# A change to a kernel

A Trainium2 kernel in raw Bass. Each change is traced through the code before it is run; then its result is given, and at the end why.

## The inputs

From the reference program:

~~~python
D_MODEL = 1024
BATCH = 1
SEQ = 512
DEPTH = 2
GRID_W = 64
CTX_LEN = 256
N_MIXERS = 2
N_GLA_LAYERS = (DEPTH + 1) // 2
N_MLA_LAYERS = DEPTH // 2
EPS = 1e-6
GLA_HEADS = 4
GLA_DK = D_MODEL // 2 // GLA_HEADS
GLA_DV = D_MODEL // GLA_HEADS
GLA_GATE_RANK = 16
GLA_GATE_NORMALIZER = 16.0
GLA_CHUNK = 64
GLA_IN = 2 * GLA_HEADS * GLA_DK + 2 * GLA_HEADS * GLA_DV
MLA_HEADS = 8
MLA_NOPE = 128
MLA_ROPE = 64
MLA_QK = MLA_NOPE + MLA_ROPE
MLA_V = 128
MLA_Q_RANK = 384
MLA_KV_RANK = 256
MLA_DOWN = MLA_Q_RANK + MLA_KV_RANK + MLA_ROPE
ROPE_THETA = 10000.0
ROPE_FREQS = MLA_ROPE // 4
Q_BLOCK = 128
D_FF = 2816
CONV_W = 3
CHUNK = 64
HEAD_DIM = 64
H_A = 8
LEFT_CHUNKS = 8
REL_MAX = 256
H_B = 4
H_C = 8
H_IDX = 4
D_IDX = 64
TOPK_MAX = 256
H_X = 4
MEM_LEN = 256
D_FF_2 = -(-8 * D_MODEL // (3 * 256)) * 256
QB = 128
W_A = H_A * HEAD_DIM
W_B = H_B * 2 * HEAD_DIM
W_C = H_C * HEAD_DIM
N_IN = 3 * W_A + 3 * W_B + 3 * W_C + H_IDX * D_IDX + D_IDX + H_IDX + 3 * D_MODEL
def setup_inputs(seed=0):
    out = dict(first_inputs(seed))
    for name, value in second_inputs(seed + 1).items():
        if name != "x":
            out[name + "_2"] = value
    return out
def setup_inputs(seed=0):
    import zlib
    import numpy as np
    out = dict(_drawn_inputs(seed))
    spreads = {}
    factors = {'gla_gate_b': 3.245,
     'gla_out_norm': 3.416,
     'mla_q_lora_norm': 8.0,
     'mla_kv_lora_norm': 3.79,
     'mla_q_norm': 8.0,
     'mla_k_norm': 8.0,
     'ffn_conv_b': 3.058,
     'norm_cross_2': 6.989,
     'mem_norm_2': 4.821}
    for name, (base, spread) in spreads.items():
        noise = np.random.default_rng([zlib.crc32(name.encode()), seed]).standard_normal(out[name].shape)
        drawn = base * np.exp(spread * noise) if base else spread * noise
        out[name] = __import__('jax').numpy.asarray(drawn.astype(out[name].dtype))
    for name, factor in factors.items():
        out[name] = (out[name] * factor).astype(out[name].dtype)
    return out
~~~

## The kernel

This version passes the check below. Parts that the changes do not touch are left out, as marked.

~~~python
import math
from contextlib import ExitStack
import numpy as np
import concourse.bass as bass
from concourse import mybir
F32 = mybir.dt.float32
F32R = mybir.dt.float32r
ALU = mybir.AluOpType
ACT = mybir.ActivationFunctionType
AXX = mybir.AxisListType.X
P = 128
D = 1024
DT = D // P
CTX, SEQ = 256, 512
# ... lines 15 to 23 left out
GLA_H, GLA_DK, GLA_DV, GLA_C = 4, 128, 256, 64
# ... lines 25 to 27 left out
HD = 64
# ... lines 29 to 32 left out
STAGE = 14756
# ... lines 34 to 47 left out
def shape_constants():
# ... lines 49 to 54 left out
    for name, half in (("perm_axial", 16), ("perm_half", 32)):
        first = (i // half) % 2 == 0
# ... lines 57 to 78 left out
        self.at = {}
        self.bank = {}
        self.chunk = {}
def build(nc, io, counts):
    known = counts.known
    ctx = ExitStack()
    with ctx:
# ... lines 86 to 96 left out
        eps = sb("eps", [P, 1])
# ... lines 98 to 103 left out
        HALF = DT * TOK
        WHOLE = 2 * HALF + STAGE
        shared = sb("shared", [P, WHOLE])
        base = nc.lookup_mloc(shared).addr
        def overlay(name, shape, dtype, at_word):
            return nc.alloc_sbuf_tensor_at(name, shape, dtype, offset=base + 4 * at_word)
# ... lines 110 to 126 left out
        def mat(name):
            return mats[:, MATS.index(name), :]
# ... lines 129 to 146 left out
        pe_done = ctx.enter_context(nc.semaphore("pe_done"))
        act_done = ctx.enter_context(nc.semaphore("act_done"))
        dve_done = ctx.enter_context(nc.semaphore("dve_done"))
# ... lines 150 to 158 left out
        def mark(e, *keys):
            counts.n[e] = counts.n.get(e, 0) + 1
            for k in keys:
                counts.at.setdefault(k, {})[e] = counts.n[e]
            return 1
        def at(key, e=None):
            if known is None:
                return 1
            if e is None:
                (n,) = known.at[key].values()
                return n
            return known.at[key].get(e, 0)
# ... lines 171 to 191 left out
        def piece(key, parts, split=False):
            plan.append((key, parts, split))
        def pieces(key, w, a, b, split=False, width=256):
            for i, c0 in enumerate(range(a, b, width)):
                piece((key, i), [(0, cols(w, c0, min(c0 + width, b)))], split)
        def weights_list():
# ... lines 198 to 214 left out
            def ffn(tag, up, down, extra):
# ... lines 216 to 220 left out
                def downs(g):
                    rows = down[128 * group(g)[0]:128 * (group(g)[-1] + 1), :]
# ... lines 223 to 272 left out
        for i, (key, parts, split) in enumerate(plan):
# ... lines 274 to 303 left out
        def slot_rest_dve(key):
            hi, lo = slot_parts(key)
# ... lines 306 to 331 left out
        def split_weights(key, half=None):
# ... lines 333 to 359 left out
        def take(key, bank=None):
            if bank is None:
                bank = turn[0] % 6
                turn[0] += 1
            counts.bank[key] = bank
            if bank_user[bank] is not None:
                if by_act := at(("free", bank_user[bank]), "act"):
                    nc.tensor.wait_ge(act_done, by_act)
                if by_dve := at(("free", bank_user[bank]), "dve"):
                    nc.tensor.wait_ge(dve_done, by_dve)
            bank_user[bank] = key
            return ps[:, bank, :]
        def bank_of(key):
            return ps[:, known.bank[key] if known else 0, :]
# ... lines 374 to 386 left out
        def norm_pe(items, bank=None):
            for key, src, sq, dst, mean, gains, shifts, r in items:
                n = src[0].shape[-1]
                k = src[0].shape[0]
                out = take(("ms", key), bank)[0:k, 0:n]
                for i in range(len(src)):
                    nc.tensor.wait_ge(act_done, at(("sq", key, i)))
                    m = nc.tensor.matmul(out, mean[0:k, 0:k], sq[i], start=(i == 0), stop=(i == len(src) - 1))
                m.then_inc(pe_done, mark("pe", ("ms", key)))
# ... lines 396 to 407 left out
        def squares_act(item):
            key, src, sq = item[0:3]
            for i in range(len(src)):
                nc.scalar.activation(sq[i], src[i], ACT.Square).then_inc(act_done, mark("act", ("sq", key, i)))
        def rstd_act(items, j, shift=True):
            key, src, sq, dst, mean, gains, shifts, r = items[j]
# ... lines 414 to 418 left out
            nc.scalar.wait_ge(pe_done, at(("ms", key)))
            nc.scalar.activation(r, bank_of(("ms", key))[0:k, 0:n], ACT.Ln, bias=eps[0:k, :]).then_inc(act_done, mark("act", ("ln", key), ("free", ("ms", key))))
            nc.scalar.wait_ge(act_done, at(("ln", key)))
            nc.scalar.activation(r, r, ACT.Exp, scale=-0.5).then_inc(act_done, mark("act", ("rstd", key)))
# ... lines 423 to 426 left out
        def shift_act(key, dst, shifts):
            if shifts is None:
                return
            for i in range(len(dst)):
                nc.scalar.wait_ge(dve_done, at(("scaled", key, i)))
                nc.scalar.activation(dst[i], dst[i], ACT.Identity, bias=shifts[i]).then_inc(act_done, mark("act", ("normed", key)))
        def norm_dve(items):
            for key, src, sq, dst, mean, gains, shifts, r in items:
                nc.vector.wait_ge(act_done, at(("rstd", key)))
                for i in range(len(src)):
                    m = nc.vector.scalar_tensor_tensor(dst[i], src[i], gains[i], r, ALU.mult, ALU.mult)
                    m.then_inc(dve_done, mark("dve", ("scaled", key, i), *([("normed", key)] if shifts is None else [])))
# ... lines 439 to 486 left out
        def square_act(spec, i):
            key, groups, gains, shifts = spec
# ... lines 489 to 498 left out
        def square_sum_dve(spec, i):
            if i < 0 or not summed_squares(spec)[i] or raw(spec):
                return
            key, groups, gains, shifts = spec
# ... lines 503 to 513 left out
        def raw_act(spec, n):
            key, groups, gains, shifts = spec
            nc.scalar.wait_ge(dve_done, at(("res", key, n, CTX)))
            nc.scalar.activation(MH[:, n, :], X[:, n, CTX:TOK], ACT.Identity, scale=gains(n, 0)).then_inc(
                act_done, mark("act", ("raw_high", key, n)))
        def raw_dve(spec, n):
            key, groups, gains, shifts = spec
            nc.vector.wait_ge(act_done, at(("raw_high", key, n)))
            nc.vector.scalar_tensor_tensor(ML[:, n, :], X[:, n, CTX:TOK], gains(n, 0), MH[:, n, :].bitcast(F32),
                                           ALU.mult, ALU.subtract).then_inc(dve_done, mark("dve", ("raw_low", key, n)))
# ... lines 524 to 537 left out
        def raw_scaled_dve(spec, dst, out, done):
            nc.vector.wait_ge(pe_done, at(out))
            nc.vector.tensor_tensor(dst, bank_of(out), norm_buffers(spec)[1][:, CTX:TOK], ALU.mult).then_inc(
                dve_done, mark("dve", ("free", out), done))
        def mean_pe(spec, i):
            key, groups, gains, shifts = spec
# ... lines 544 to 551 left out
            for t0, tn in token_parts(spec, u0, un):
                bank = 7 if t0 == groups[-1][0] else 6
                first = min(j for j in range(len(tiles)) if (t0, tn) in token_parts(spec, *tiles[j][1:]) and own_product(spec, j))
# ... lines 555 to 559 left out
        def hr_act(spec, t0, tn):
# ... lines 561 to 563 left out
            nc.scalar.activation(r, bank_of(("hms", key, t0))[:, 0:tn], ACT.Ln, bias=eps[:, :]).then_inc(
                act_done, mark("act", ("hln", key, t0), ("free", ("hms", key, t0))))
            nc.scalar.wait_ge(act_done, at(("hln", key, t0)))
            nc.scalar.activation(r, r, ACT.Exp, scale=-0.5).then_inc(act_done, mark("act", ("hr", key, t0)))
        def hnorm_act(spec, between=lambda i: None):
            key, groups, gains, shifts = spec
            if raw(spec):
                split_act(after(first_piece(spec)))
            for t0, tn in reversed(groups):
                hr_act(spec, t0, tn)
                for i, (k, u0, un) in enumerate(norm_tiles(groups)):
                    if u0 == t0:
# ... lines 576 to 578 left out
                        nc.scalar.activation(hs(k, t0, tn, groups is MAIN)[0], norm_buffers(spec)[0][:, i % 3, 0:tn], ACT.Identity,
                                             bias=shifts(k, 0 if t0 else 1) if shifts else 0.0).then_inc(
# ... lines 581 to 588 left out
        def hnorm_dve(spec, between=lambda i: None):
            key, groups, gains, shifts = spec
# ... lines 591 to 627 left out
        def first_mms3(spec, tiles):
            key, groups, gains, shifts = spec
# ... lines 630 to 656 left out
        def ada_pe(l, c, bank=None):
# ... lines 658 to 666 left out
        def ada_turn_pe(l, c, bank=None):
# ... lines 668 to 672 left out
        def ada_act(l, c):
# ... lines 674 to 677 left out
            nc.scalar.copy(ada_rows[:, c % 2, 0:P], bank_of(("ada", l, c))[:, 0:P]).then_inc(
# ... lines 679 to 694 left out
        def residual_pe(key, act_in, groups, spec, chunks=None, passes=None):
# ... lines 696 to 730 left out
        def residual_dve(key, groups, g, spec, early=()):
# ... lines 732 to 781 left out
        def stage_load(key, pairs):
            for dst, src in pairs:
                nc.gpsimd.dma_start(dst, src).then_inc(stage_loaded, 16)
# ... lines 785 to 789 left out
        def start_act():
# ... lines 791 to 796 left out
            for (key, src, sq, *_rest) in norms["n0"]:
                for k in range(DT):
                    nc.scalar.activation(sq[k], src[k], ACT.Square).then_inc(act_done, mark("act", ("sq", key, k)))
# ... lines 800 to 816 left out
        def input_round_act(part, ks):
            key, src, sq, dst, mean, gains, shifts, r = norms["n0"][part]
            for k in ks:
                nc.scalar.wait_ge(dve_done, at(("mod", 0, k // 4)))
                nc.scalar.wait_ge(dve_done, at(("scaled", key, k)))
                nc.scalar.activation(input_high(part, k), dst[k], ACT.Identity, bias=shifts[k]).then_inc(
                    act_done, mark("act", ("in_rounded", part, k)))
        def input_rest_dve(part, ks):
            key, src, sq, dst, mean, gains, shifts, r = norms["n0"][part]
            for k in ks:
                nc.vector.wait_ge(act_done, at(("in_rounded", part, k)))
                nc.vector.scalar_tensor_tensor(input_low(part, k), dst[k], shifts[k], input_high(part, k).bitcast(F32),
                                               ALU.add, ALU.subtract).then_inc(dve_done, mark("dve", ("in_split", part, k)))
# ... lines 830 to 833 left out
        def gate_w1_rest_dve():
            b = gla_buf()
            nc.vector.wait_ge(act_done, at(("w1_rounded",)))
            nc.vector.tensor_tensor(b["w1_lo"], b["w1"], b["w1_hi"].bitcast(F32), ALU.subtract).then_inc(
                dve_done, mark("dve", ("w1_split",)))
        def first_means_pe(part):
            key, src, sq, dst, mean, gains, shifts, r = part
            out = take(("ms", key))[:, 0:r.shape[1]]
            nc.tensor.wait_ge(dve_done, at(("sq_sum", key)))
            for k in (5, 6, 7):
                nc.tensor.wait_ge(act_done, at(("sq", key, k)))
                m = nc.tensor.matmul(out, mean, sq[k], start=(k == 5), stop=(k == 7))
            m.then_inc(pe_done, mark("pe", ("ms", key)))
# ... lines 847 to 856 left out
        def start_dve():
            nc.vector.memset(eps[:, :], EPS).then_inc(dve_done, mark("dve", ("eps",)))
# ... lines 859 to 862 left out
            for key, src, sq, *_rest in (ctx_part, main_part):
                for k in range(1, 6):
                    nc.vector.wait_ge(act_done, at(("sq", key, k)))
                    if k > 1:
                        nc.vector.wait_ge(dve_done, at(("sq_sum", key, k - 1)))
                    nc.vector.tensor_tensor(sq[k], sq[k], sq[k - 1], ALU.add).then_inc(
# ... lines 869 to 928 left out
        def gla_z_act():
            for t0, tn in reversed(ALL):
                nc.scalar.wait_ge(pe_done, at(("z", t0)))
                nc.scalar.copy(gb["z"][0:48, t0:t0 + tn], bank_of(("z", t0))[0:48, 0:tn]).then_inc(
# ... lines 933 to 997 left out
        def proj_act(h, what, i):
# ... lines 999 to 1002 left out
            elif what in ("q", "k"):
# ... lines 1004 to 1009 left out
                nc.scalar.activation(buf[:, t0:t0 + tn], bank_of((what, h, t0))[:, 0:tn], ACT.Identity,
                                     scale=GLA_DK ** -0.5 if what == "q" else 1.0).then_inc(
                                         act_done, mark("act", (what + "s", h), ("free", (what, h, t0))))
            elif what == "abs":
                t0, tn = ALL[i]
                for d in range(2):
# ... lines 1016 to 1018 left out
                    nc.scalar.activation(gb["E", d][:, t0:t0 + tn], bank_of(("g", h, d, t0))[:, 0:tn], ACT.Abs,
                                         bias=v("gate_b", 4 * d + h)).then_inc(
                                             act_done, mark("act", ("abs", h, d), ("abs_part", h, i), ("free", ("g", h, d, t0))))
            elif what == "soft":
                E = gb["E", i]
                nc.scalar.wait_ge(act_done, at(("abs", h, i)))
                nc.scalar.activation(E, E, ACT.Exp, scale=-1.0).then_inc(act_done, mark("act", ("eabs", h, i)))
                nc.scalar.wait_ge(act_done, at(("eabs", h, i)))
                nc.scalar.activation(E, E, ACT.Ln, bias=1.0).then_inc(act_done, mark("act", ("softplus", h, i)))
            elif what == "E1":
                nc.scalar.wait_ge(dve_done, at(("B", h, i)))
                nc.scalar.activation(gb["E", i], gb["B", i, p], ACT.Exp, scale=1.0 / GATE_NORM).then_inc(
                    act_done, mark("act", ("E1", h, i)))
            elif what == "E2":
                nc.scalar.wait_ge(dve_done, at(("QD", h, i)))
                nc.scalar.activation(gb["E", i], gb["B", i, p], ACT.Exp, scale=-1.0 / GATE_NORM).then_inc(
                    act_done, mark("act", ("E2", h, i)))
            elif what == "E3":
                nc.scalar.wait_ge(dve_done, at(("rest", h, i)))
                nc.scalar.activation(gb["E", i], gb["E", i], ACT.Exp, scale=1.0 / GATE_NORM).then_inc(
                    act_done, mark("act", ("E3", h, i)))
            elif what == "v":
# ... lines 1041 to 1043 left out
                nc.scalar.copy(gb["V", p][:, i, :], bank_of(("v", h, i))[:, 0:256]).then_inc(
# ... lines 1045 to 1047 left out
            else:
                for half in range(2):
                    nc.scalar.wait_ge(pe_done, at(("kt", h, i, half)))
                    nc.scalar.copy(gb["KT", i, p][:, 3 * half:3 * half + 3, :],
                                   bank_of(("kt", h, i, half))[:, 0:384].rearrange("p (t c) -> p t c", c=P)).then_inc(
# ... lines 1053 to 1056 left out
        def proj_dve(h, what, i):
# ... lines 1058 to 1071 left out
            elif what == "B":
# ... lines 1073 to 1075 left out
                nc.vector.tensor_tensor(G, G, E, ALU.subtract).then_inc(dve_done, mark("dve", ("G", h, i)))
# ... lines 1077 to 1084 left out
            elif what == "KI":
# ... lines 1086 to 1091 left out
                nc.vector.tensor_tensor(chunks(E), bl, chunks(B), ALU.subtract).then_inc(dve_done, mark("dve", ("rest", h, i)))
# ... lines 1093 to 1136 left out
        def mask_gla_dve(h, s):
            for d in range(2):
# ... lines 1139 to 1143 left out
                nc.vector.tensor_tensor(gb["A", d][:, s % 2, :], bank_of(("a", h, s))[:, 128 * d:128 * d + 128],
                                        mat(("mask_fwd", "mask_bwd")[d]), ALU.mult).then_inc(
                                            dve_done, mark("dve", ("A", h, s, d), ("free", ("a", h, s))))
        def state_gla_dve(h, s):
# ... lines 1148 to 1153 left out
            for i in range(2):
                for d in range(2):
# ... lines 1156 to 1158 left out
                    if n < 11:
# ... lines 1160 to 1165 left out
                        nc.vector.scalar_tensor_tensor(
                            gb["S", d][:, (n + 1) % 3, :], gb["S", d][:, n % 3, :], gb["EL", d, p][:, c:c + 1],
                            bank_of(("kv", h, s, c % 2))[:, 256 * d:256 * d + 256], ALU.mult, ALU.add).then_inc(
# ... lines 1169 to 1188 left out
                nc.scalar.activation(gb["SQ"][:, j % 2, :], head_tile(h, t), ACT.Square, scale=1.0 / 16.0,
                                     accum_out=gb["MS"][:, 0, h, t:t + 1]).then_inc(
                                         act_done, mark("act", ("hm", h), ("hsq_dump", h, j)))
        def head_rstd_act(h):
            r = gb["MS"][:, 1, h, 0:6]
            nc.scalar.wait_ge(act_done, at(("hm", h)))
            nc.scalar.activation(r, gb["MS"][:, 0, h, 0:6], ACT.Ln, bias=eps[:, :]).then_inc(act_done, mark("act", ("hln", h)))
            nc.scalar.wait_ge(act_done, at(("hln", h)))
            nc.scalar.activation(r, r, ACT.Exp, scale=-0.5).then_inc(act_done, mark("act", ("hr", h)))
# ... lines 1198 to 1227 left out
        def after_r(n):
# ... lines 1229 to 1237 left out
        def gla_y_rest_dve(h):
            for n in (2 * h, 2 * h + 1):
                nc.vector.wait_ge(act_done, at(("gy_rounded", n)))
                nc.vector.tensor_tensor(Y_LO[:, n, :], Y[:, n, CTX:TOK], Y_HI[:, n, :].bitcast(F32), ALU.subtract).then_inc(
                    dve_done, mark("dve", ("gy_split", n)))
        def gla_r_act(n, i):
# ... lines 1244 to 1248 left out
            nc.scalar.activation(Y[:, n, t0:t0 + tn], bank_of(("r", n, t0))[:, 0:tn], ACT.Silu).then_inc(
# ... lines 1250 to 1430 left out
        def rest_inter_dve(tag, j, t0):
            g, k = place(j)
            nc.vector.wait_ge(act_done, at(("inter_rounded", tag, j)))
            nc.vector.tensor_tensor(IL[:, g % 2, k, t0:TOK], conv[:, j % 2, 0, t0:TOK],
                                    IH[:, g % 2, k, t0:TOK].bitcast(F32), ALU.subtract).then_inc(
# ... lines 1436 to 1442 left out
        def conv_act(tag, l, groups, g, extra):
            for j in group(g):
# ... lines 1445 to 1448 left out
                for part in range(2):
                    t = 22 * part + j
                    for t0, tn in groups if j else reversed(groups):
                        key = ("up", tag, j, part, t0)
                        nc.scalar.wait_ge(pe_done, at(key))
                        nc.scalar.activation(
                            conv[:, j % 2, part, t0:t0 + tn], bank_of(key)[:, 0:tn], ACT.Identity,
                            scale=v("conv_w", 132 * l + 44 + t), bias=v("conv_b", 44 * l + t)).then_inc(
# ... lines 1457 to 1490 left out
        def swiglu_act(tag, g):
            for j in group(g):
# ... lines 1493 to 1498 left out
                else:
# ... lines 1500 to 1504 left out
                    nc.scalar.activation(gate, bank_of(key), ACT.Silu).then_inc(
# ... lines 1506 to 1508 left out
        def swiglu_dve(tag, g):
            for j in group(g):
# ... lines 1511 to 1520 left out
                else:
# ... lines 1522 to 1525 left out
                    nc.vector.tensor_tensor(value, bank_of(key), gate, ALU.mult).then_inc(
# ... lines 1527 to 1654 left out
        def attention(name, items, scale, P_, PT, small, combine=None, P1=None, banks=None):
# ... lines 1656 to 1711 left out
            def smax_dve(i):
                it = items[i]
                for c in range(len(it["prods"])):
# ... lines 1715 to 1719 left out
                    elif it["mask"] is not None:
                        if i >= 3:
                            nc.vector.wait_ge(pe_done, at((name, "t", i - 3, 0)))
                        bias, ready = it["mask"]
# ... lines 1724 to 1726 left out
                        nc.vector.tensor_tensor(S, s, bias, ALU.add).then_inc(dve_done, mark("dve", (name, "biased", i), *[("free", k) for k in skeys(i, c)], *([("bias_free", name[1], it["head"])] if name[2] == 0 else [])))
# ... lines 1728 to 1734 left out
                    nc.vector.tensor_scalar(sm(i, c, 1), sm(i, c, 0), -scale, None, ALU.mult).then_inc(dve_done, mark("dve", (name, "nmax", i, c)))
# ... lines 1736 to 1755 left out
            def exp_act(i):
# ... lines 1757 to 1764 left out
                for c in range(len(it["prods"])):
# ... lines 1766 to 1769 left out
                    nc.scalar.activation(p, s, ACT.Exp, scale=scale,
                                                     bias=sm(i, c, 1), accum_out=sm(i, c, 2)).then_inc(act_done, mark("act", (name, "e", i, c), (name, "e", i), *([] if biased else [("free", k) for k in skeys(i, c)])))
# ... lines 1772 to 1796 left out
        def pair_attention(name, items, P_, PT, small, s_banks, t_banks, o_banks, t_lag, pv_lag):
# ... lines 1798 to 1847 left out
            def smax_dve(i):
                it = items[i]
                nc.vector.wait_ge(pe_done, at((name, "scores", i)))
                src = scores_of(i)
                if name[2:] == (2,) and i == 0:
                    nc.vector.wait_ge(dve_done, at(("mask", name[1])))
                if it["bias"] is not None:
                    bias, ready = it["bias"]
# ... lines 1856 to 1859 left out
                    nc.vector.tensor_tensor(probs(i), src, bias, ALU.add).then_inc(
# ... lines 1861 to 1863 left out
                    src = probs(i)
                nc.vector.tensor_reduce(sm(i, 0), src, AXX, ALU.max, negate=True).then_inc(dve_done, mark("dve", (name, "nmax", i)))
# ... lines 1866 to 1873 left out
            def exp_act(i):
                biased = items[i]["bias"] is not None
# ... lines 1876 to 1878 left out
                src = probs(i) if biased else scores_of(i)
                for e in range(2):
                    nc.scalar.activation(probs(i)[:, e, :], src[:, e, :], ACT.Exp, bias=sm(i, 0)[:, e:e + 1],
# ... lines 1882 to 1901 left out
        def rope_pe(items, perm, banks=(None,)):
            for i, (key, a, k, ready) in enumerate(items):
# ... lines 1904 to 1908 left out
                mms(out, [(mat(perm)[0:k, 0:k], a)]).then_inc(pe_done, mark("pe", ("rot", key)))
        def rope_dve(items, tab, tmp):
            for i, (key, a, k, ready) in enumerate(items):
# ... lines 1912 to 1915 left out
                nc.vector.tensor_tensor(u, bank_of(("rot", key))[0:k, :], tab[0:k, 1, :], ALU.mult).then_inc(dve_done, mark("dve", ("ru", key), ("free", ("rot", key))))
# ... lines 1917 to 1919 left out
        def half_swap_pool(turn, rows, made, free=()):
# ... lines 1921 to 1925 left out
            k = rows.shape[1]
            for q in range(4):
                to, src = 32 * q, 32 * (q ^ 1)
                nc.gpsimd.dma_start(half_rows(turn)[to:to + 32, 0:k, :], rows[src:src + 32, :, :]).then_inc(half_moved[r], 16)
        def half_rope_dve(turn, items):
            r = turn % 2
            nc.vector.wait_ge(half_moved[r], 64 * (turn // 2 + 1))
            for i, (key, a) in enumerate(items):
                u = half_rows(turn)[:, i, :]
                nc.vector.tensor_tensor(u, u, btab[:, 1, :], ALU.mult).then_inc(dve_done, mark("dve", ("ru", key)))
                nc.vector.tensor_tensor(a, a, btab[:, 0, :], ALU.mult).then_inc(dve_done, mark("dve", ("rc", key)))
# ... lines 1937 to 1942 stand in the diff
        K4 = ma(4, TOK)
        V4 = ma(2, 6, 256)
        assert ma.at <= 2 * HALF
        ma = Carve(2 * HALF, arena_c)
        MP = ma(2, 2, TOK)
        QP = ma(2, SEQ)
        tabs = ma(2, SEQ)
        MR = ma(2, SEQ)
        MS = ma(32)
# ... lines 1952 to 1974 stand in the diff
            for t0, tn in ALL:
                add(("kpe", t0), [KPE[:, t0:t0 + tn]], "mean64", [v("k_norm_rope", 0)])
            for g in range(4):
                if g == 0:
                    add(("qp", g), [QP[:, g % 2, :]], "mean64", [v("q_norm_rope", 0)])
                for e in range(2):
                    add(("q", g, e), [Q4[:, 2 * (g % 2) + e, :]], "mean128", [v("q_norm_nope", 0)])
                if g:
                    add(("qp", g), [QP[:, g % 2, :]], "mean64", [v("q_norm_rope", 0)])
                for e in range(2):
                    for t0, tn in ALL:
                        add(("k", g, e, t0), [K4[:, 2 * (g % 2) + e, t0:t0 + tn]], "mean128", [v("k_norm_nope", 0)])
            return items
        LN = latent_norms()
        def lsq_act(key):
            (key, src, sq, dst, mean, gains, shifts, r), after_ms, after_r = LN[key]
            nc.scalar.wait_ge(act_done, at(("made", key)))
            for i in range(len(src)):
# ... lines 1993 to 2005 stand in the diff
            nc.scalar.wait_ge(act_done, at(("ln", key)))
            nc.scalar.activation(r, r, ACT.Exp, scale=-0.5).then_inc(act_done, mark("act", ("rstd", key)))
        def lmean_dve(key):
            norm_dve([LN[key][0]])
        down_tiles = ([(("dq", n), CQ[:, n, :], MAIN) for n in range(3)]
                      + [(("dkv", n), CKV[:, n, :], ALL) for n in range(2)] + [(("dkv", 2), KPE, ALL)])
        def down_first_pe():
            w0 = split_weights(("mla_down", 0))
            tiles = [(take((("dq", n), CTX)), lambda k, n=n: two(w0, k, 128 * n, 128 * n + 128), CTX, SEQ) for n in range(2)]
            first_mms3(hnorms["n1"], tiles).then_inc(pe_done, mark("pe", (("dq", 0), CTX), (("dq", 1), CTX),
                                                                   split_used(("mla_down", 0))))
        def down_tile_pe(n):
# ... lines 2018 to 2021 left out
            name, dst, groups = down_tiles[n]
# ... lines 2023 to 2030 left out
        def down_tile_act(n):
            name, dst, groups = down_tiles[n]
            if n % 2 == 0 and n:
                split_act(after(("mla_down", n // 2)))
            off = TOK - dst.shape[-1]
            for t0, tn in reversed(groups):
                nc.scalar.wait_ge(pe_done, at((name, t0)))
                nc.scalar.copy(dst[:, t0 - off:t0 - off + tn], bank_of((name, t0))[:, 0:tn]).then_inc(
# ... lines 2039 to 2046 left out
        def fill_bank(first):
            if first:
                return None
            fill_turn[0] += 1
            return 6 + fill_turn[0] % 2
        def unit_pe(g, unit, first=False):
# ... lines 2053 to 2057 left out
            elif what == "uq":
                nc.tensor.wait_ge(dve_done, at(("normed", ("cq",))))
                w = weights(wq).rearrange("p t (h c) -> p t h c", c=192)
                m = mms(take(("uq", g, a), fill_bank(first)), [(w[:, k, a, 0:128], CQ[:, k, :]) for k in range(3)])
                m.then_inc(pe_done, mark("pe", ("uq", g, a), used(wq)))
            elif what == "uqr":
                nc.tensor.wait_ge(dve_done, at(("normed", ("cq",))))
                w = weights(wq).rearrange("p t (h c) -> p t h c", c=192)
                out = take(("uqr", g), fill_bank(first))
# ... lines 2067 to 2070 left out
            elif what == "uk":
                e, i = a
                t0, tn = ALL[i]
                nc.tensor.wait_ge(dve_done, at(("normed", ("ckv", t0))))
                w = weights(wkv).rearrange("p t (h c) -> p t h c", c=256)
                m = mms(take(("uk", g, a), fill_bank(first))[:, 0:tn], [(w[:, k, e, 0:128], CKV[:, k, t0:t0 + tn]) for k in range(2)])
                m.then_inc(pe_done, mark("pe", ("uk", g, a), used(wkv)))
            elif what == "uv":
                nc.tensor.wait_ge(dve_done, at(("normed", ("ckv", ALL[a >= 2][0]))))
                w = weights(wkv).rearrange("p t (h c) -> p t h c", c=256)
                out = take(("uv", g, a), fill_bank(first))[:, 0:256].rearrange("p (h c) -> p h c", c=128)
# ... lines 2082 to 2088 stand in the diff
                w = weights(("mla_out", a // 2))
                if a == 0:
                    nc.tensor.wait_ge(act_done, at(("mO", 11)))
                m = mms(take(("mla_half", a), fill_bank(first)),
                        [(w[:, k, a % 2 * 128:a % 2 * 128 + 128], MO[:, k, :]) for k in range(6)])
                m.then_inc(pe_done, mark("pe", ("mla_half", a), used(("mla_out", a // 2))))
        def unit_act(g, unit):
            what, a = unit
            if what in ("uq", "uqr", "uk") and g >= 2:
                nc.scalar.wait_ge(pe_done, at(("mscores", 4 * g - 5)))
            if what == "down":
                down_tile_act(a)
            elif what == "uq":
                nc.scalar.wait_ge(pe_done, at(("uq", g, a)))
                nc.scalar.copy(Q4[:, 2 * (g % 2) + a, :], bank_of(("uq", g, a))).then_inc(
                    act_done, mark("act", ("free", ("uq", g, a)), ("made", ("q", g, a))))
            elif what == "uqr":
                nc.scalar.wait_ge(pe_done, at(("uqr", g)))
                nc.scalar.copy(QP[:, g % 2, :], bank_of(("uqr", g))).then_inc(
                    act_done, mark("act", ("free", ("uqr", g)), ("made", ("qp", g))))
            elif what == "uk":
# ... lines 2110 to 2112 left out
                nc.scalar.copy(K4[:, 2 * (g % 2) + e, t0:t0 + tn], bank_of(("uk", g, a))[:, 0:tn]).then_inc(
                    act_done, mark("act", ("free", ("uk", g, a)), ("made", ("k", g, e, t0))))
            elif what == "mean":
                lmean_ln_act(a)
        def unit_late_act(unit):
            what, a = unit
            if what == "sq":
                lsq_act(a)
            elif what == "mean":
                lmean_exp_act(a)
        def unit_dve(g, unit):
            what, a = unit
            if what == "down":
                down_tile_dve(a)
            elif what == "uv":
                if g >= 2:
                    nc.vector.wait_ge(pe_done, at(("mpv", 4 * g - 5)))
# ... lines 2130 to 2135 stand in the diff
                if a:
                    need_load(nc.vector, "axial")
                rope_dve(kpe_rope if a else q_rope(g), tabs, RT[:, a:a + 1, :])
            elif what == "out":
                nc.vector.wait_ge(pe_done, at(("mla_half", a)))
                x = X[:, a, CTX:TOK]
                nc.vector.scalar_tensor_tensor(x, bank_of(("mla_half", a)), mod_gate(1, 0)(a, 0), x, ALU.mult, ALU.add).then_inc(
                    dve_done, mark("dve", ("free", ("mla_half", a)), ("half_added",)))
        def latent_first_units():
            u = [("down", n) for n in range(3)] + [("sq", ("cq",)), ("down", 3), ("mean", ("cq",)), ("down", 4), ("down", 5)]
# ... lines 2146 to 2149 left out
            u += [("sq", key) for key in normed[:2]]
            for i, key in enumerate(normed):
                u += beside[i:i + 1]
                u += [("sq", later) for later in normed[i + 2:i + 3]]
                u.append(("mean", key))
                if key == ("qp", 0):
                    u.append(("rot", 1))
                if key == ("q", 0, 0):
                    u.append(("rot", 0))
            return u + [("uv", 3), ("uv", 4), ("uv", 5)]
        def latent_fill(g):
            q0, q1, qp = ("q", g, 0), ("q", g, 1), ("qp", g)
            k = [("k", g, e, t0) for e in range(2) for t0, tn in ALL]
            return [[("uq", 0), ("uq", 1)], [("uqr", 0), ("uk", (0, 0))], [("uk", (0, 1)), ("sq", q0), ("sq", q1)],
                    [("uk", (1, 0)), ("mean", q0)], [("uk", (1, 1)), ("mean", q1), ("sq", qp)], [("uv", 0), ("uv", 1), ("sq", k[0])],
                    [("uv", 2), ("mean", qp), ("sq", k[1])], [("uv", 3), ("mean", k[0]), ("sq", k[2])],
                    [("uv", 4), ("mean", k[1]), ("sq", k[3]), ("rot", 0)],
                    [("uv", 5), ("mean", k[2])], [("mean", k[3])], []]
# ... lines 2168 to 2182 left out
        def mscores_pe(i):
# ... lines 2184 to 2189 left out
            out = [[take(("mS", i, e, c), 2 * e + c)[:, 0:kn] for c, (k0, kn) in enumerate(KEYS)] for e in range(2)]
            for e in range(2):
                h = 2 * (g % 2) + e
                for c, (k0, kn) in enumerate(KEYS):
                    nc.tensor.matmul(out[e][c], Q4[:, h, qs], K4[:, h, k0:k0 + kn], start=True, stop=False)
            for c, (k0, kn) in enumerate(KEYS):
# ... lines 2196 to 2199 left out
        def mturn_pe(i, e):
            nc.tensor.wait_ge(dve_done, at(("mp", i)))
            for c in range(2):
                out = take(("mT", i, e, c), turn_bank(i, e, c))
                for k in range(3):
                    m = nc.tensor.transpose(out[:, 128 * k:128 * k + 128],
                                            MP[:, i % 2, e, 384 * c + 128 * k:384 * c + 128 * k + 128], mat("ident"))
# ... lines 2207 to 2228 left out
        def mexp_act(i):
# ... lines 2230 to 2232 left out
            for e in range(2):
                nc.scalar.activation(MP[:, i % 2, e, :], mscores_of()[:, e, :], ACT.Exp, scale=MLA_SCALE, bias=msm(i, 1)[:, e:e + 1],
# ... lines 2235 to 2249 left out
        def latent_pe():
            for unit in latent_first_units():
                unit_pe(0, unit, True)
            for s in range(MLA_N + 1):
                g, slots = latent_slots(s)
                if s < MLA_N:
                    mscores_pe(s)
                for unit in slots[0]:
# ... lines 2258 to 2260 left out
                for unit in slots[1]:
# ... lines 2262 to 2264 left out
                for unit in slots[2]:
# ... lines 2266 to 2269 left out
        def latent_act():
# ... lines 2271 to 2273 left out
            for s in range(MLA_N + 1):
                g, slots = latent_slots(s)
                for e in range(2):
                    for unit in slots[e]:
                        unit_act(g, unit)
                    if s:
                        mpt_act(s - 1, e)
                    for unit in slots[e]:
                        unit_late_act(unit)
                if s < MLA_N:
                    mexp_act(s)
                for unit in slots[2]:
                    unit_act(g, unit)
                    unit_late_act(unit)
# ... lines 2288 to 2293 stand in the diff
                g, slots = latent_slots(s)
                for unit in slots[0]:
                    if unit[0] == "uv":
                        unit_dve(g, unit)
                if s < MLA_N:
                    mmax_dve(s)
                for unit in slots[1]:
                    if unit[0] == "uv":
                        unit_dve(g, unit)
                for unit in slots[0] + slots[1]:
                    if unit[0] != "uv":
                        unit_dve(g, unit)
                for unit in slots[2]:
# ... lines 2307 to 2310 left out
                for unit in slots[2]:
# ... lines 2312 to 2314 left out
        def m_at(at, *shape):
            return Carve(at, arena_m)(*shape)
        OO = {0: m_at(0, 4, SEQ), 2: m_at(2048, 4, SEQ), 1: m_at(15680, 4, SEQ)}
        KB = {0: m_at(4096, 4, SEQ), 2: m_at(8192, 4, SEQ), 1: m_at(4096, 4, SEQ)}
# ... lines 2319 to 2339 left out
        YTB = m_at(14400, 2, SEQ)
# ... lines 2341 to 2361 left out
        def half_move(l, h):
            turn = len(HALVES) * l + h
            what, a = HALVES[h]
            if what == "idx":
                rows = m_at(15680 + 512 * a[0], len(a), SEQ)
                made = [("dve" if n < 2 else "act", ("ips", l, n)) for n in a]
            else:
                n, j = a
                rows = (OO, KB)[n][what][:, j:j + 2, :]
                made = [("act", ("qks", l, what, n, j + 1))]
                if (what, a) == (2, (0, 0)):
                    made.append(("pe", ("lg", l, 3, 3)))
# ... lines 2374 to 2395 left out
        def idx_act(l):
            nc.scalar.wait_ge(pe_done, at(("ip", l, 2)))
            for e in range(2):
                nc.scalar.copy(KIX[64 * e:64 * e + 64, :], bank_of(("ip", l, 2))[0:64, :]).then_inc(
                    act_done, mark("act", ("ips", l, 2)))
            nc.scalar.copy(WIT[64:68, :], bank_of(("ip", l, 2))[64:68, :]).then_inc(
# ... lines 2402 to 2481 left out
        def qk_copy_act(part):
            _, l, b, n, t, c = part
            key = part[:5]
            if c == 3:
# ... lines 2486 to 2488 left out
                nc.scalar.activation((OO, KB)[n][b][:, t, :], ps[:, FILL[t % 2], :], ACT.Identity,
                                     scale=1.0 if n else HD ** -0.5).then_inc(
# ... lines 2491 to 2591 left out
        def pair_steps_dve(l, b, nxt, rounds):
# ... lines 2593 to 2604 left out
            first = 2 if nxt == 2 else 6
# ... lines 2606 to 2633 left out
        def bias_ready(l, h):
            def ready(eng):
                eng.wait_ge(bias_loaded[(8 * l + h) % 3], 16 * ((8 * l + h) // 3 + 1))
                eng.memset(TT[0:64, (8 * l + h) % 3, 448:512], NEG).then_inc(dve_done, mark("dve", ("bias", l, h)))
                eng.wait_ge(dve_done, at(("bias", l, h)))
# ... lines 2639 to 2651 left out
        def mix_attention(l, b):
# ... lines 2653 to 2665 left out
            for hp in range(4):
                for qt in range(4):
                    n = 128 * qt + 128
                    qs = slice(128 * qt, 128 * qt + 128)
                    if b == 0:
                        bias = (bias_pair(l, hp, qt), pair_bias_ready(l, hp) if qt == 0 else None)
                    else:
                        m = MQ[qt]
                        bias = (m.rearrange("p (o n) -> p o n", o=1).broadcast_to([P, 2, n]), None)
# ... lines 2675 to 2688 left out
        def lambda_rest_dve(l):
            nc.vector.wait_ge(act_done, at(("le", l)))
            nc.vector.tensor_tensor(LAM[:, 5:6], LAM[:, 3:4], LAM[:, 2:3], ALU.subtract).then_inc(dve_done, mark("dve", ("ld", l)))
# ... lines 2692 to 2735 left out
        def sigmoid_act(l, b, c, j):
# ... lines 2737 to 2742 left out
            nc.scalar.activation(g, ps[:, gate_bank(b, c, j), :], ACT.Exp, scale=-1.0).then_inc(
                act_done, mark("act", ("free", key), ("gexp", l, i)))
            nc.scalar.wait_ge(act_done, at(("gexp", l, i)))
            nc.scalar.activation(g, g, ACT.Ln, bias=1.0).then_inc(act_done, mark("act", ("gln", l, i)))
            nc.scalar.wait_ge(act_done, at(("gln", l, i)))
            nc.scalar.activation(g, g, ACT.Exp, scale=-1.0).then_inc(act_done, mark("act", ("sig", l, i)))
# ... lines 2749 to 2754 left out
        def gated_dve(l, b, c, j):
# ... lines 2756 to 2759 left out
            dst = y if b == 0 else YTB[:, i % 2, :]
# ... lines 2761 to 2766 left out
            nc.vector.tensor_tensor(dst, bank_of(("mu", l, b, c, j)), GSB[:, i % 2, :], ALU.mult).then_inc(
                dve_done, mark("dve", ("free", ("mu", l, b, c, j)), ("gated", l, i)))
            if b:
                nc.vector.wait_ge(dve_done, at(("gated", l, i)))
                nc.vector.tensor_tensor(y, y, dst, ALU.add).then_inc(dve_done, mark("dve", ("summed", l, i)))
# ... lines 2772 to 2808 left out
        def o_rest_dve(l, b):
            for k in range(4):
# ... lines 2811 to 2813 left out
                nc.vector.tensor_tensor(o_low(b, k), OO[b][:, k, :], OH[b][k].bitcast(F32), ALU.subtract).then_inc(
# ... lines 2815 to 2853 left out
        def y_rest_dve(l, ks):
            for k in ks:
                nc.vector.wait_ge(act_done, at(("y_rounded", l, k)))
                nc.vector.tensor_tensor(ML[:, k, :], Y2[k], MH[:, k, :].bitcast(F32), ALU.subtract).then_inc(
# ... lines 2858 to 2914 left out
        def cross_act(l):
            for n, dst, w in (("xk", XK, CTX), ("xq", XQ, SEQ)):
                if n == "xq":
                    split_act(after(("xq", l)))
                for j in range(2):
                    nc.scalar.wait_ge(pe_done, at((n, l, j)))
                    nc.scalar.activation(dst[:, j, :], bank_of((n, l, j))[:, 0:w], ACT.Identity,
                                         scale=HD ** -0.5 if n == "xq" else 1.0).then_inc(
# ... lines 2923 to 2937 left out
        def xv_act(l, t):
            nc.scalar.wait_ge(pe_done, at(("xv", l, t)))
            nc.scalar.copy(XV[:, t, :], bank_of(("xv", l, t))[:, 0:CTX]).then_inc(
# ... lines 2941 to 2972 left out
        def memory_norm():
            a = Carve(3 * SEQ + TOK)
            x = [X[:, k, 0:CTX] for k in range(DT)]
            sq = a(DT, CTX)
# ... lines 2977 to 3021 left out
        def _(sp):
            sp.dma_start(X[:, :, :], io["xT"]).then_inc(x_loaded, 16)
            for i, (key, parts, split) in enumerate(plan):
# ... lines 3025 to 3031 left out
                for c0, src in parts:
                    sp.dma_start(slot[:, :, c0:c0 + src.shape[2]], src).then_inc(slot_loaded[i % SLOTS], 16)
# ... lines 3034 to 3142 left out
def kernel(**inputs):
# ... lines 3144 to 3165 left out
    at = np.clip(384 + np.arange(P)[:, None] - np.arange(SEQ)[None], -63, 256) + 63
# ... lines 3167 to 3173 left out
    first = Counts()
# ... lines 3175 to 3179 left out
~~~

## The check

Each version is built for the chip and then run in the instruction-level simulator with its race detector on. The run must end, and the outputs must be finite and agree with the reference within bounds. A version can fail by a data race, a semaphore race, a deadlock, NaN or inf, wrong values, a read of memory that it has not written, or a refusal by the build. The simulator fills memory that was never written with NaN and refuses most reads of bytes that still belong to an earlier tile.

## Change 1, to the kernel above

~~~diff
--- before.py
+++ after.py
@@ -1937,6 +1937,7 @@
                 nc.vector.wait_ge(dve_done, at(("rc", key)))
                 nc.vector.tensor_tensor(a, a, u, ALU.add).then_inc(dve_done, mark("dve", ("roped", key)))
         arena_c = overlay("arena_c", [P, WHOLE], F32, 0)
+        arena_cr = overlay("arena_cr", [P, WHOLE], F32R, 0)
         ma = Carve(0, arena_c)
         MO = ma(8, SEQ)
         Q4 = ma(4, SEQ)
@@ -1952,23 +1953,33 @@
         CQ = ma(3, SEQ)
         CKV = ma(2, TOK)
         KPE = ma(TOK)
+        sq_at = ma.at
         SQ = ma(3, SEQ)
         MPT = ma(2, TOK)
+        sq_hi_at, mean_r_at = ma.at, ma.at + 2 * SEQ
+        ma(2 * SEQ + 2 * P)
         RT = spare
+        MEAN_R = {"mean128": arena_cr[:, mean_r_at:mean_r_at + P], "mean64": arena_cr[:, mean_r_at + P:mean_r_at + 2 * P]}
+        MEAN_OF = {"mean384": ("mean128", 1.0 / 3.0), "mean256": ("mean128", 0.5), "mean128": ("mean128", 1.0), "mean64": ("mean64", 1.0)}
         MLA_SCALE = 192 ** -0.5
+        sq_parts = {}
         def latent_norms():
-            items, slots, rows = {}, [], []
+            items, slots, rows, tiles_of = {}, [], [], []
+            sq_parts.clear()
             def add(key, tiles, mean, gains):
                 sq, after_ms = [], []
-                for t in tiles:
-                    n = len(slots)
+                for i, t in enumerate(tiles):
+                    n, w = len(slots), t.shape[-1]
                     after_ms.append(slots[n - 3] if n >= 3 else None)
-                    sq.append(SQ[:, n % 3, 0:t.shape[-1]])
+                    sq.append(SQ[:, n % 3, 0:w])
+                    hi, lo = sq_hi_at + SEQ * (n % 2), sq_at + SEQ * (n % 3)
+                    sq_parts[key, i] = (arena_cr[:, hi:hi + w], arena_cr[:, lo:lo + w], tiles_of[n - 2] if n >= 2 else None)
+                    tiles_of.append((key, i))
                     slots.append(key)
                 after_r = rows[-2] if len(rows) >= 2 else None
                 r = MR[:, len(rows) % 2, 0:tiles[0].shape[-1]]
                 rows.append(key)
-                items[key] = ((key, tiles, sq, tiles, mat(mean), gains, None, r), after_ms, after_r)
+                items[key] = ((key, tiles, sq, tiles, MEAN_OF[mean], gains, None, r), after_ms, after_r)
             add(("cq",), [CQ[:, k, :] for k in range(3)], "mean384", [v("q_lora_norm", k) for k in range(3)])
             for t0, tn in ALL:
                 add(("ckv", t0), [CKV[:, k, t0:t0 + tn] for k in range(2)], "mean256", [v("kv_lora_norm", k) for k in range(2)])
@@ -1993,13 +2004,37 @@
                 if after_ms[i]:
                     nc.scalar.wait_ge(pe_done, at(("ms", after_ms[i])))
                 nc.scalar.activation(sq[i], src[i], ACT.Square).then_inc(act_done, mark("act", ("sq", key, i)))
+        def lsq_dve(key):
+            (key, src, sq, dst, mean, gains, shifts, r), after_ms, after_r = LN[key]
+            for i in range(len(src)):
+                hi, lo, hi_after = sq_parts[key, i]
+                if hi_after:
+                    nc.vector.wait_ge(pe_done, at(("ms_tile", *hi_after)))
+                nc.vector.wait_ge(act_done, at(("sq", key, i)))
+                nc.vector.tensor_copy(hi, sq[i]).then_inc(dve_done, mark("dve", ("sq_hi", key, i)))
+                nc.vector.wait_ge(dve_done, at(("sq_hi", key, i)))
+                nc.vector.tensor_tensor(lo, sq[i], hi.bitcast(F32), ALU.subtract).then_inc(dve_done, mark("dve", ("sq_lo", key, i)))
+        def mean_matrices_dve():
+            for name, m in MEAN_R.items():
+                nc.vector.tensor_copy(m, mat(name)).then_inc(dve_done, mark("dve", ("mean_r",)))
+        def lmean_pe(key, bank):
+            (key, src, sq, dst, (mean, scale), gains, shifts, r), after_ms, after_r = LN[key]
+            k, n = src[0].shape
+            out = take(("ms", key), bank)[0:k, 0:n]
+            nc.tensor.wait_ge(dve_done, at(("mean_r",)))
+            for i in range(len(src)):
+                hi, lo, hi_after = sq_parts[key, i]
+                nc.tensor.wait_ge(dve_done, at(("sq_lo", key, i)))
+                nc.tensor.matmul(out, MEAN_R[mean][0:k, 0:k], hi[0:k, :], start=(i == 0), stop=False)
+                m = nc.tensor.matmul(out, MEAN_R[mean][0:k, 0:k], lo[0:k, :], start=False, stop=(i == len(src) - 1))
+                m.then_inc(pe_done, mark("pe", ("ms_tile", key, i), *([("ms", key)] if i == len(src) - 1 else [])))
         def lmean_ln_act(key):
             (key, src, sq, dst, mean, gains, shifts, r), after_ms, after_r = LN[key]
             k, n = r.shape
             if after_r:
                 nc.scalar.wait_ge(dve_done, at(("scaled", after_r, len(LN[after_r][0][1]) - 1)))
             nc.scalar.wait_ge(pe_done, at(("ms", key)))
-            nc.scalar.activation(r, bank_of(("ms", key))[0:k, 0:n], ACT.Ln, bias=eps[0:k, :]).then_inc(
+            nc.scalar.activation(r, bank_of(("ms", key))[0:k, 0:n], ACT.Ln, scale=mean[1], bias=eps[0:k, :]).then_inc(
                 act_done, mark("act", ("ln", key), ("free", ("ms", key))))
         def lmean_exp_act(key):
             r = LN[key][0][7]
@@ -2082,7 +2117,7 @@
                 m = mms(out, [(CKV[:, k, 128 * a:128 * a + 128], w[:, k, :, 128:256]) for k in range(2)])
                 m.then_inc(pe_done, mark("pe", ("uv", g, a), used(wkv)))
             elif what == "mean":
-                norm_pe([LN[a][0]], fill_bank(first))
+                lmean_pe(a, fill_bank(first))
             elif what == "rot":
                 rope_pe(kpe_rope if a else q_rope(g), "perm_axial", (fill_bank(first),))
             elif what == "out":
@@ -2130,6 +2165,8 @@
                 nc.vector.wait_ge(pe_done, at(("uv", g, a)))
                 nc.vector.tensor_copy(V4[:, g % 2, a, :], bank_of(("uv", g, a))[:, 0:256]).then_inc(
                     dve_done, mark("dve", ("free", ("uv", g, a)), ("vmade", g)))
+            elif what == "sq":
+                lsq_dve(a)
             elif what == "mean":
                 lmean_dve(a)
             elif what == "rot":
@@ -2288,6 +2325,7 @@
                 if s:
                     mo_act(s - 1)
         def latent_dve():
+            mean_matrices_dve()
             for unit in latent_first_units():
                 unit_dve(0, unit)
             for s in range(MLA_N + 1):
~~~

### Trace

1. The diff, in order.
 - Hunk 1 adds `arena_cr`, an F32R overlay on the same words as `arena_c`.
 - Hunk 2 carves `2 * SEQ + 2 * P` words after MPT for two `hi` slots and two rounded mean matrices. It adds `MEAN_R`, `MEAN_OF` and `sq_parts`. `items` now holds a (name, scale) pair instead of `mat(mean)`.
 - Hunk 3 adds `lsq_dve`, `mean_matrices_dve` and `lmean_pe`, with keys `sq_hi`, `sq_lo`, `mean_r` and `ms_tile`. Ln gets `scale=mean[1]`.
 - Hunk 4 makes the PE "mean" unit call `lmean_pe`.
 - Hunk 5 makes the DVE "sq" unit call `lsq_dve`.
 - Hunk 6 starts `latent_dve` with `mean_matrices_dve()`.

2. Space. TOK is 768, HALF is 6144 and WHOLE is 12288 + 14756 = 27044 words. From 2*HALF: MP 3072, QP 1024, tabs 1024, MR 1024 and MS 32 give 6176. CQ 1536, CKV 1536 and KPE 768 give 10016. SQ 1536 gives 11552 and MPT 1536 gives 13088. The new 1280 words end at 14368. That is 57472 bytes of 59024, so 1552 bytes remain. `hi` lies at 13088 to 14111 and the matrices at 14112 to 14367. `sq_at` = `ma.at` before SQ, and MR has been carved by then, so the offsets are absolute if `ma.at` is absolute. `assert ma.at <= 2 * HALF` and `Carve(2 * HALF, arena_c)` confirm that it is.

3. Operand legality. `tensor_copy(hi, sq[i])` writes F32R from F32 in SBUF. The subtraction reads `hi.bitcast(F32)` and writes F32R, as `gate_w1_rest_dve` does. Both matmul operands are F32R, in SBUF, and were rounded by their writers. The output is at most 512 fp32 columns, one bank. The first matmul has `start=(i == 0)` and all later ones False, so each group opens once. No build refusal appears here.

4. Values. `mean384` becomes mean128 × 1/3 and `mean256` becomes mean128 × 0.5, applied inside Ln before eps, so Ln(mean + eps) is kept. The matrix entries implied by these names, 1/128 and 1/64, are powers of two and survive rounding. hi + lo carries the square nearly at full precision. `norm_dve` unpacks `mean` but never uses it. The arithmetic closes.

5. In-place `lo` over `sq[i]`: does anyone still need the square? DVE copies it, waits for `sq_hi`, then subtracts element by element over the same words. PE no longer reads the F32 square. The next ACT write of slot n%3 waits for `("ms", after_ms[i])`, whose increment is on the last matmul of the key of tile n-3. That matmul follows the `lo` read, and matmuls complete in program order. Closed by that wait.

6. The `hi` slots, n%2. Tiles: cq 0,1,2; ckv(0) 3,4; ckv(256) 5,6; kpe 7,8; qp0 9; q 10,11; k 12 to 15. For n=2, DVE waits for `("ms_tile", ("cq",), 0)`, which PE raises after reading both parts of tile 0. For n=7 it waits for tile 5. DVE's own read of the old `hi` is covered too, because PE waited for `sq_lo` of that tile. No overwrite race.

7. Can the new DVE wait close a cycle at cq? DVE sits in `sq cq` at i=2 until PE reaches `mean cq`. PE has `down 3` first. It uses the same 256-wide piece as `down 2`, and the banks of earlier down tiles are freed by ACT copies. ACT's `lsq_act(cq)` has no `after_ms`. PE's tile 0 needs only `sq_lo` 0, already issued. So tile 0 is multiplied and tile 2 goes on. `down_tile_pe` and `down_tile_dve` are partly left out; nothing printed makes `down 3` need a later DVE instruction.

8. The rest of the first units. The order is sq of keys 0 and 1, then for each i: `beside[i]`, sq of key i+2, mean of key i. Taking the keys in LN order after cq, `sq ckv(256)` waits for tiles 3 and 4, multiplied in `mean ckv(0)`, whose own `sq_lo` came earlier. ACT already had a wait on that mean for tile 6. `sq kpe(0)`, tile 7, waits for tile 5, multiplied in `mean ckv(256)` at i=1. PE must first pass `mean ckv(0)` and `beside[1]`. If `beside[1]` were "uk", it would need `normed ckv(0)`, which DVE makes only after `sq kpe(0)`: a deadlock. The list is in left-out lines. `sq` of qp0 happens at i=2, q(0,0) at i=3, q(0,1) at i=4 and the first k at i=5, so their copies have to precede those points. That ordering favours "uqr" and "uq" first, which need only `normed cq`. This stays open but leans to safe. From i=1 on, tile n-2 belongs to the mean at position i itself, and its `sq_lo` is earlier.

9. The fill loop, g=1: q0 16, q1 17, qp 18, k 19 to 22. Entry 2 does sq 16 and 17, which wait for tiles 14 and 15, both finished. Entry 4's sq 18 waits for tile 16, mean at entry 3. Entry 5's sq 19 waits for 17, mean at entry 4. Entry 6 lists `mean qp` before sq 20, which waits for 18. Entries 7 and 8 repeat this with 19 and 20. At g=2, sq 23 and 24 wait for 21 and 22, meant at entries 9 and 10. DVE runs `mmax_dve(s)` before these units, so `mexp_act(s)` is not held up by them. ACT's sq comes before `mexp_act` in slots 0 and 1, and `mpt_act(s-1)` depends on the earlier step's probabilities. No cycle.

10. Semaphore keys. `("mean_r",)` is marked twice and the last count wins, so PE waits for both copies. `ms_tile` and `ms` ride one increment of the same matmul. `sq_lo` carries DVE's count only. `at(...)` finds one engine for each.

11. `mean_matrices_dve` writes with no wait. Are stage words 14112 to 14367 still read by something? It follows `hnorm_dve`'s work. ACT may still read `norm_buffers` then. `Carve(3 * SEQ + TOK)` in `memory_norm` hints that those buffers lie at the low end of their arena, though the placement is left out. `spare` is left out also. `mats` was already read by DVE in the GLA masks, so its load is ordered earlier on this engine.

12. Weighing. No printed line gives a certain fault. The riskiest new access is `hi` rewritten in a two-slot ring, closed by `nc.vector.wait_ge(pe_done, at(("ms_tile", *hi_after)))`. The remaining risks are a deadlock if `beside[1]` needs `normed ckv(0)`, and a race over the newly used stage words. The forecast is a pass.

Verdict before the run: it passes the check (chance of passing: 72 in 100).

### Result

The version passed the check. It also gave the right result on a Trainium2 chip.

## Why change 1 passed

A near version deadlocked:

~~~text
DeadlockException: Deadlock detected!
simulate(): machine quiescent with 20 timeline(s) still parked — deadlock:
  core 0 I-23331: parked on SemWait { wait: SyncWait { sync_type: semaphore, id: 100, ant_name: Some("pe_done"), wait_mode: sem_ge_imm, wait_value: Some(618), wait_reg: None }, receive_overhead_ns: 8 }
  core 0 I-29376: parked on SemWait { wait: SyncWait { sync_type: semaphore, id: 100, ant_name: Some("pe_done"), wait_mode: sem_ge_imm, wait_value: Some(618), wait_reg: None }, receive_overhead_ns: 11 }
[cut]
~~~

From that version to this one:

~~~diff
--- before.py
+++ after.py
@@ -1965,5 +1965,5 @@
         sq_parts = {}
         def latent_norms():
-            items, slots, rows = {}, [], []
+            items, slots, rows, tiles_of = {}, [], [], []
             sq_parts.clear()
             def add(key, tiles, mean, gains):
@@ -1974,5 +1974,6 @@
                     sq.append(SQ[:, n % 3, 0:w])
                     hi, lo = sq_hi_at + SEQ * (n % 2), sq_at + SEQ * (n % 3)
-                    sq_parts[key, i] = (arena_cr[:, hi:hi + w], arena_cr[:, lo:lo + w], slots[n - 2] if n >= 2 else None)
+                    sq_parts[key, i] = (arena_cr[:, hi:hi + w], arena_cr[:, lo:lo + w], tiles_of[n - 2] if n >= 2 else None)
+                    tiles_of.append((key, i))
                     slots.append(key)
                 after_r = rows[-2] if len(rows) >= 2 else None
@@ -2009,5 +2010,5 @@
                 hi, lo, hi_after = sq_parts[key, i]
                 if hi_after:
-                    nc.vector.wait_ge(pe_done, at(("ms_tile", hi_after)))
+                    nc.vector.wait_ge(pe_done, at(("ms_tile", *hi_after)))
                 nc.vector.wait_ge(act_done, at(("sq", key, i)))
                 nc.vector.tensor_copy(hi, sq[i]).then_inc(dve_done, mark("dve", ("sq_hi", key, i)))
@@ -2027,5 +2028,5 @@
                 nc.tensor.matmul(out, MEAN_R[mean][0:k, 0:k], hi[0:k, :], start=(i == 0), stop=False)
                 m = nc.tensor.matmul(out, MEAN_R[mean][0:k, 0:k], lo[0:k, :], start=False, stop=(i == len(src) - 1))
-                m.then_inc(pe_done, mark("pe", ("ms_tile", key), *([("ms", key)] if i == len(src) - 1 else [])))
+                m.then_inc(pe_done, mark("pe", ("ms_tile", key, i), *([("ms", key)] if i == len(src) - 1 else [])))
         def lmean_ln_act(key):
             (key, src, sq, dst, mean, gains, shifts, r), after_ms, after_r = LN[key]
~~~

The place most likely to break was the two-slot `hi` ring inside the three-tile key `("cq",)`. Tile 2 reuses the slot of tile 0, both under one key. `lsq_dve` waits for `at(("ms_tile", *hi_after))`, here `("ms_tile", ("cq",), 0)`. PE raises it after tile 0's two matmuls, which need from DVE `mean_r` and `sq_lo` 0, both already issued. The wait both protects the slot and can be met.

The near version marked `("ms_tile", key)` for every tile. `mark` stores `counts.at.setdefault(k, {})[e] = counts.n[e]`, so the last tile's count wins. DVE before tile 2 then waited for PE's matmuls on tile 2, which wait for `sq_lo` 2, issued later on that same DVE queue: a cycle. Only `("cq",)` has tiles n and n-2 under one key.

The message shows two instructions parked on `pe_done` at 618. It names no engine. Likely they are this DVE wait and ACT's wait for `("ms", ("cq",))` in `lmean_ln_act`, since both keys share one increment. In `latent_first_units` that mean comes before the square of tile 3. The deciding rule comes from the code: a repeated key means its last increment.

The trace in hindsight. Steps 6 and 7 decided it: step 6 places tile 2 behind `("ms_tile", ("cq",), 0)`, and step 7 shows that tile 0 does not need `sq_lo` 2. Its words "needs only `sq_lo` 0" leave out PE's wait for `mean_r`, which DVE issues still earlier, so the conclusion holds. Step 10 states that "the last count wins", the mechanism of the near deadlock, but applies it only to `mean_r`.

Step 7 rested partly on the left-out down-tile lines, step 8 on the unseen `beside` list, step 4 on matrix entries inferred from names, and step 11 on a guessed stage layout. The result settles the first-unit ordering doubt of step 8. It shows no race from the `mean_r` writes of step 11 in the simulator, and the chip run also gave the right result.

To carry over. When a buffer ring is narrower than the tiles under one key, check that the reuse wait names the tile's own count: a key marked repeatedly yields the last count, which may depend on the waiting instruction itself.
